# A change to a kernel

A Trainium2 kernel in raw Bass for eight cores. Each change is traced through the code before it is run; then its result is given, and at the end why.

## The reference

~~~python
import jax, jax.numpy as jnp
from jax import lax
import numpy as np
D_MODEL = 1024
BATCH = 8
SEQ = 2048
DEPTH = 1
DEC_BATCH = 128
DEC_SEQ = 1
PAST_LEN = 16384
PAGE_SIZE = 128
EXPAND = 2
D_MIX = EXPAND * D_MODEL
D_POOL = D_MIX // 2
D_RET = D_MIX - D_POOL
POOL_WINDOWS = (2, 4, 8, 16)
N_POOL_GROUPS = len(POOL_WINDOWS)
POOL_GROUP = D_POOL // N_POOL_GROUPS
POOL_BUF = max(POOL_WINDOWS) - 1
N_HEADS = 8
HEAD_DIM = D_RET // N_HEADS
D_IN_PROJ = 2 * D_POOL + 4 * D_RET
N_META = 16
CHUNK = 128
ROPE_BASE = 10000.0
EPS = 1e-6
kernel_name = "hymba_pool_retention_step"
def rms_norm(x, w):
    xf = x.astype(jnp.float32)
    y = xf * lax.rsqrt(jnp.mean(xf * xf, axis=-1, keepdims=True) + EPS)
    return (y * w.astype(jnp.float32)).astype(x.dtype)
def retention_log_decay():
    return jnp.log(1.0 - 2.0 ** (-5.0 - jnp.arange(N_HEADS, dtype=jnp.float32)))
def rotary(x, pos):
    half = HEAD_DIM // 2
    inv = ROPE_BASE ** (-jnp.arange(half, dtype=jnp.float32) / half)
    ang = pos.astype(jnp.float32)[:, None] * inv[None, :]
    cos, sin = jnp.cos(ang), jnp.sin(ang)
    x1, x2 = x[..., :half], x[..., half:]
    return jnp.concatenate([x1 * cos - x2 * sin, x1 * sin + x2 * cos], axis=-1)
def split_heads(t):
    b, L, _ = t.shape
    return t.reshape(b, L, N_HEADS, HEAD_DIM).transpose(0, 2, 1, 3)
def layer_inputs(h, norm_w, w_in, pos):
    hn = rms_norm(h, norm_w)
    proj = hn @ w_in
    o1 = D_POOL
    o2 = 2 * D_POOL
    o3 = o2 + D_RET
    o4 = o3 + D_RET
    o5 = o4 + D_RET
    u, gp, q, k, v, gr = jnp.split(proj, [o1, o2, o3, o4, o5], axis=-1)
    q = rotary(split_heads(q).astype(jnp.float32), pos)
    k = rotary(split_heads(k).astype(jnp.float32), pos) * (HEAD_DIM ** -0.5)
    v = split_heads(v).astype(jnp.float32)
    return u, gp, q, k, v, gr
def pool_mixer(u, buf, pos, w_grp, scale):
    b, L, _ = u.shape
    ext = jnp.concatenate([buf, u], axis=1).astype(jnp.float32)
    c = jnp.concatenate([jnp.zeros((b, 1, D_POOL), jnp.float32), jnp.cumsum(ext, axis=1)], axis=1)
    end = c[:, POOL_BUF + 1:]
    parts = []
    for g, w in enumerate(POOL_WINDOWS):
        sl = slice(g * POOL_GROUP, (g + 1) * POOL_GROUP)
        start = c[:, POOL_BUF + 1 - w: POOL_BUF + 1 - w + L, sl]
        cnt = jnp.minimum(pos + 1, w).astype(jnp.float32)[None, :, None]
        parts.append((end[..., sl] - start) / cnt)
    pooled = jnp.concatenate(parts, axis=-1) - u.astype(jnp.float32)
    pooled = pooled.reshape(b, L, N_POOL_GROUPS, POOL_GROUP)
    mixed = jnp.einsum("blgc,gcd->blgd", pooled, w_grp.astype(jnp.float32)).reshape(b, L, D_POOL)
    mixed = mixed * scale.astype(jnp.float32)
    return mixed.astype(u.dtype), ext[:, -POOL_BUF:].astype(u.dtype)
def retention_block(S, q, k, v, log_g):
    L = q.shape[2]
    idx = jnp.arange(L, dtype=jnp.float32)
    diff = idx[:, None] - idx[None, :]
    dmask = jnp.where(diff >= 0, jnp.exp(log_g[:, None, None] * jnp.maximum(diff, 0.0)), 0.0)
    scores = jnp.einsum("bhld,bhmd->bhlm", q, k) * dmask[None]
    inner = jnp.einsum("bhlm,bhmv->bhlv", scores, v)
    q_dec = q * jnp.exp(log_g[:, None] * (idx[None, :] + 1.0))[None, :, :, None]
    cross = jnp.einsum("bhld,bhdv->bhlv", q_dec, S)
    k_dec = k * jnp.exp(log_g[:, None] * (L - 1.0 - idx[None, :]))[None, :, :, None]
    S_new = jnp.exp(log_g * L)[None, :, None, None] * S + jnp.einsum("bhld,bhlv->bhdv", k_dec, v)
    return S_new, inner + cross
def retention_prompt(q, k, v, log_g):
    b, h, L, d = q.shape
    S0 = jnp.zeros((b, h, d, d), jnp.float32)
    S, o_meta = retention_block(S0, q[:, :, :N_META], k[:, :, :N_META], v[:, :, :N_META], log_g)
    n_chunks = (L - N_META) // CHUNK
    def to_chunks(t):
        return t[:, :, N_META:].reshape(b, h, n_chunks, CHUNK, d).transpose(2, 0, 1, 3, 4)
    def step(s, xs):
        return retention_block(s, xs[0], xs[1], xs[2], log_g)
    S, o_chunks = lax.scan(step, S, (to_chunks(q), to_chunks(k), to_chunks(v)))
    o_rest = o_chunks.transpose(1, 2, 0, 3, 4).reshape(b, h, n_chunks * CHUNK, d)
    return S, jnp.concatenate([o_meta, o_rest], axis=2)
def merge_branches(pool_o, gp, ret_o, gr, ret_norm_w, w_out):
    b, h, L, d = ret_o.shape
    rn = ret_o * lax.rsqrt(jnp.mean(ret_o * ret_o, axis=-1, keepdims=True) + EPS)
    rn = rn.transpose(0, 2, 1, 3).reshape(b, L, D_RET) * ret_norm_w.astype(jnp.float32)
    ret_y = (rn * jax.nn.silu(gr.astype(jnp.float32))).astype(pool_o.dtype)
    pool_y = pool_o * jax.nn.silu(gp)
    return jnp.concatenate([pool_y, ret_y], axis=-1) @ w_out
def setup_inputs(seed: int = 0) -> dict:
    key = jax.random.key(seed)
    ks = jax.random.split(key, 12)
    f32 = jnp.float32
    nrm = jax.random.normal
    return {
        "x_prompt": nrm(ks[0], (BATCH, SEQ, D_MODEL), f32),
        "x_sample": nrm(ks[1], (DEC_BATCH, DEC_SEQ, D_MODEL), f32),
        "state_ret": nrm(ks[2], (DEPTH, DEC_BATCH, N_HEADS, HEAD_DIM, HEAD_DIM), f32),
        "state_pool": nrm(ks[3], (DEPTH, DEC_BATCH, POOL_BUF, D_POOL), f32),
        "meta_tokens": nrm(ks[4], (N_META, D_MODEL), f32),
        "norm_w": 1.0 + 0.1 * nrm(ks[5], (DEPTH, D_MODEL), f32),
        "w_in": nrm(ks[6], (DEPTH, D_MODEL, D_IN_PROJ), f32) * D_MODEL ** -0.5,
        "w_pool": nrm(ks[7], (DEPTH, N_POOL_GROUPS, POOL_GROUP, POOL_GROUP), f32) * POOL_GROUP ** -0.5,
        "pool_scale": 1.0 + 0.1 * nrm(ks[8], (DEPTH, D_POOL), f32),
        "ret_norm_w": 1.0 + 0.1 * nrm(ks[9], (DEPTH, D_RET), f32),
        "w_out": nrm(ks[10], (DEPTH, D_MIX, D_MODEL), f32) * D_MIX ** -0.5,
        "final_norm_w": 1.0 + 0.1 * nrm(ks[11], (D_MODEL,), f32),
    }
def reference(x_prompt, x_sample, state_ret, state_pool, meta_tokens, norm_w, w_in, w_pool,
              pool_scale, ret_norm_w, w_out, final_norm_w):
    log_g = retention_log_decay()
    b_p = x_prompt.shape[0]
    meta = jnp.broadcast_to(meta_tokens.astype(x_prompt.dtype)[None], (b_p, N_META, D_MODEL))
    h_p = jnp.concatenate([meta, x_prompt], axis=1)
    pos_p = jnp.arange(h_p.shape[1], dtype=jnp.int32)
    h_s = x_sample
    pos_s = PAST_LEN + jnp.arange(x_sample.shape[1], dtype=jnp.int32)
    ret_p, ret_s, buf_p_list, buf_s_list = [], [], [], []
    for l in range(DEPTH):
        u, gp, q, k, v, gr = layer_inputs(h_p, norm_w[l], w_in[l], pos_p)
        buf0 = jnp.zeros((b_p, POOL_BUF, D_POOL), u.dtype)
        pool_o, buf_p = pool_mixer(u, buf0, pos_p, w_pool[l], pool_scale[l])
        S_p, ret_o = retention_prompt(q, k, v, log_g)
        h_p = h_p + merge_branches(pool_o, gp, ret_o, gr, ret_norm_w[l], w_out[l])
        u, gp, q, k, v, gr = layer_inputs(h_s, norm_w[l], w_in[l], pos_s)
        pool_o, buf_s = pool_mixer(u, state_pool[l].astype(u.dtype), pos_s, w_pool[l], pool_scale[l])
        S_s, ret_o = retention_block(state_ret[l].astype(jnp.float32), q, k, v, log_g)
        h_s = h_s + merge_branches(pool_o, gp, ret_o, gr, ret_norm_w[l], w_out[l])
        ret_p.append(S_p)
        ret_s.append(S_s)
        buf_p_list.append(buf_p)
        buf_s_list.append(buf_s)
    y_prompt = rms_norm(h_p, final_norm_w)[:, N_META:]
    y_sample = rms_norm(h_s, final_norm_w)
    ret_state_prompt = jnp.stack(ret_p, axis=0).astype(state_ret.dtype)
    ret_state_sample = jnp.stack(ret_s, axis=0).astype(state_ret.dtype)
    pool_buf_prompt = jnp.stack(buf_p_list, axis=0).astype(state_pool.dtype)
    pool_buf_sample = jnp.stack(buf_s_list, axis=0).astype(state_pool.dtype)
    return (y_prompt, y_sample, ret_state_prompt, ret_state_sample, pool_buf_prompt, pool_buf_sample)
~~~

## The kernel

This version passes the check below. Parts that the changes do not touch are left out, as marked.

~~~python
from contextlib import ExitStack
import numpy as np
import concourse.bass as bass
import concourse.mybir as mybir
from concourse.bass_utils import run_bass_kernel_spmd
F32 = mybir.dt.float32
BF16 = mybir.dt.bfloat16
ALU = mybir.AluOpType
AF = mybir.ActivationFunctionType
D = 1024
NH = 8
HD = 128
SEQ = 2048
NMETA = 16
NS = 16
PAST = 16384
EPS = 1e-6
NT = SEQ // 128
# ... lines 19 to 25 left out
class Task:
    def __init__(self, eng, fn, reads, writes, sem, cost, size, bias):
        self.eng, self.fn, self.reads, self.writes = eng, fn, list(reads), list(writes)
        self.sem, self.cost, self.size, self.bias = sem, cost, size, bias
        self.pre, self.suc = set(), set()
        self.queue, self.qsuc = None, []
class Prog:
# ... lines 33 to 43 left out
    def sb(self, name, shape, dt):
        return self.stack.enter_context(self.nc.sbuf_tensor(name, list(shape), dt))
    def ps(self, name, shape, dt):
        return self.stack.enter_context(self.nc.psum_tensor(name, list(shape), dt))
    def op(self, eng, fn, reads=(), writes=(), sem=None, cost=0.2, size=0, bias=0.0, queue=None, pad=0.0):
        t = Task(eng, fn, reads, writes, sem, cost, size, bias)
        t.pad = pad
        if queue is not None:
            t.queue = self.heads.get(queue)
            self.heads[queue] = t
        self.tasks.append(t)
        return t
# ... lines 56 to 199 left out
    def place(self, t):
        def name(b):
            return "b%d" % b.i if isinstance(b, Bank) else b
        eng, sem = t.eng, t.sem
        rds, wrs = [name(b) for b in t.reads], [name(b) for b in t.writes]
        semkey = sem or eng
# ... lines 206 to 216 left out
        if eng == "pool" and sem is None:
            add(("pool", self.cnt.get("pool", 0)))
        w = self.waited[eng]
        for k, v in deps.items():
            if w.get(k, 0) < v:
                self.streams[eng].append(("wait", k, v))
# ... lines 223 to 225 left out
        self.streams[eng].append(("ins", t.fn, semkey, inc))
# ... lines 227 to 232 left out
    def finish(self):
        for k, v in self.cnt.items():
            if self.waited["sp"].get(k, 0) < v:
                self.streams["sp"].append(("wait", k, v))
                self.waited["sp"][k] = v
    def emit(self):
# ... lines 239 to 262 left out
        def _(e):
            run(e, "sp")
HBM = 320e3
MARGIN = 0.4
SLACK = {"pe": 0.15, "act": 0.1, "dve": 0.1, "pool": 0.05, "sp": 0.05}
def c_pe(n, cols):
    return n * (max(cols / 2400.0, 0.025) + 0.0025)
def c_act(n, cols, ptr=0, acc=0):
    c = 0.186 + cols * 0.000833 + 0.093 * ptr + 0.21 * acc
    return c + (n - 1) * (c - 0.105)
def c_dve(n, cols, rate=1.0, ptr=0):
    c = 0.150 + cols / (960.0 * rate) + 0.06 * ptr
    return c + (n - 1) * (c - 0.075)
class Buf:
    def __init__(self, ap, k):
        self.ap = ap
        self.k = list(k)
TX = 4
NG = 4
WORD = (10, 11, 6, 7, 8, 9, 4, 5, 2, 3, 0, 1)
def build_program():
    nc = bass.Bass("TRN2", target_bir_lowering=False)
    def din(name, shape):
        return nc.dram_tensor(name, list(shape), F32, kind="ExternalInput").ap()
    def dout(name, shape):
        return nc.dram_tensor(name, list(shape), F32, kind="ExternalOutput").ap()
    x = din("x", [SEQ, D])
    meta = din("meta", [NMETA, D])
    xs = din("xs", [NS, D])
    S_in = din("S_in", [NH, HD, NS, HD])
    pool_in = din("pool_in", [NS * 15, D])
    w_in = din("w_in", [12, 128, 8 * 512])
    w_pool = din("w_pool", [4, 256, 256])
# ... lines 296 to 301 stand in the diff
    y = dout("y", [SEQ, D])
    ys = dout("ys", [NS, D])
    Sp = dout("Sp", [NH, HD, HD])
    Ss = dout("Ss", [NH, HD, NS, HD])
    pbp = dout("pbp", [15, D])
    pbs = dout("pbs", [NS, 15, D])
    P = Prog(nc)
    TM = 48
    w_in_bf = P.sb("w_in_bf", [128, 12, 8, 512], BF16)
# ... lines 311 to 313 left out
    normw = pack[:, 0:8]
# ... lines 315 to 318 left out
    band = pack[:, 176:496].bitcast(BF16)
# ... lines 320 to 322 left out
    xA_t = P.sb("xA", [128, D], F32)
    xr_t = P.sb("xr", [128, D], F32)
    F0_t = P.sb("F0", [128, D], F32)
    F1_t = P.sb("F1", [128, 512], F32)
    hn_t = P.sb("hn", [128, D], BF16)
    W0 = P.sb("W0", [128, D], BF16)
# ... lines 329 to 335 stand in the diff
    v_t = P.sb("v", [128, D], BF16)
    sgp_t = P.sb("sgp", [128, D], BF16)
    G_t = P.sb("G", [128, D], BF16)
    ry_t = P.sb("ry", [128, D], BF16)
    yT_t = P.sb("yT", [128, 2 * D], BF16)
    S_f32 = P.sb("S_f32", [128, D], F32)
    S_bf = P.sb("S_bf", [128, D], BF16)
# ... lines 343 to 349 stand in the diff
    sgrs = P.sb("sgrs", [128, 128], BF16)
    oT = P.sb("oT", [128, 128], F32)
    sm = P.sb("sm", [128, 32], F32)
    ss_x, rs_x, ss_r, rs_r = sm[:, 0:4], sm[:, 4:8], sm[:, 8:16], sm[:, 16:24]
    ss_f, rs_f, ss_s, rs_s = sm[:, 24:28], sm[:, 28:29], sm[:, 29:30], sm[:, 30:31]
# ... lines 355 to 360 left out
    def wo(i):
        return Buf(w_out_bf[:, i, :], ["wo%d" % i, "wo%db" % i])
    def wof(i):
        return Buf(w_out_bf[:, i, :].bitcast(F32), ["wo%d" % i, "wo%db" % i])
    def wof2(i):
        return Buf(w_out_bf[:, i:i + 2, :].rearrange("p a b -> p (a b)").bitcast(F32),
# ... lines 367 to 369 left out
    def sc(a, n):
        return Buf(scr[:, a * 512:(a + n) * 512], sck(a, n))
    def scy(a):
        return Buf(scr[:, a * 512:(a + 4) * 512], sck(a, 4))
    def scf(a, n):
        return Buf(scr[:, a * 512:(a + n) * 512].bitcast(F32), sck(a, n))
    xA = Buf(xA_t[:, :], ["xA", "xAs", "xAm", "xAh"])
    xr = Buf(xr_t[:, :], ["xr0", "xr1", "xr2", "xr3"])
    xrb = xr_t[:].bitcast(BF16)
    F0h = [Buf(F0_t[:, 0:512], ["f0a"]), Buf(F0_t[:, 512:1024], ["f0b"])]
    F1 = Buf(F1_t[:, :], ["f1"])
    Fsets = ([(F0h[0], F1), (wof(12), wof(13)), (wof(14), wof(15))], [(F0h[0], F1), (F0h[1], F1)], [(F0h[0], F1)])
    Fmode, fr = [0], [0]
    def nextF():
        fs = Fsets[Fmode[0]]
        fr[0] += 1
# ... lines 386 to 404 stand in the diff
    sgB = {}
    yTB = {}
    for t in range(1, NT + 1):
        if t <= 3:
            o = 4 * (t - 1)
            GB[t], kdB[t], vB[t] = wo(o), wo(o + 1), wo(o + 2)
            sgB[t] = wo(11 + t)
            yTB[t] = (Buf(yT_t[:, :], yTk), scy(0), scy(4))[t - 1]
        else:
            GB[t], vB[t] = Buf(G_t[:, :], ["GA", "GB"]), Buf(v_t[:, :], ["vA", "vB"])
            sgB[t] = Buf(sgp_t[:, :], ["sgA", "sgB"])
            kdB[t] = Buf(kd_t[:, :], ["kdA", "kdB"])
            yTB[t] = Buf(yT_t[:, :], yTk)
    csB = {t: Buf(csb[t % 4][:, :], ["cs%d" % (t % 4)]) for t in range(NT + 1)}
    csB[0] = Buf(xr_t[:, 768:896], ["xr3"])
# ... lines 420 to 423 left out
    def dma(eng, out, in_, reads, writes, nbytes, sem=None, bias=0.0, queue=None, pad=0.0):
        if sem is None:
            uniq[0] += 1
            sem = "d_u%d" % uniq[0]
        return P.op(eng, lambda e: e.dma_start(out=out, in_=in_), reads=reads, writes=writes, sem=sem,
                    cost=0.6 if eng == "pool" else 0.5, size=nbytes, bias=bias, queue=queue, pad=pad)
# ... lines 430 to 436 stand in the diff
        dma("pool", w_in_bf[:, blk, k0:k1, :].rearrange("p a b -> p (a b)"), w_in[blk, :, k0 * 512:k1 * 512], behind,
# ... lines 438 to 457 stand in the diff
                r = None
                for kc in range(a, a + 4):
                    w = w_out_bf[:, kc, :]
                    r = e.tensor_scalar(out=w, in0=w, scalar1=retwc[:, kc - 8:kc - 7], scalar2=None, op0=ALU.mult)
                return r
            P.op("dve", f, reads=["retwc"] + WOK[2 * a:2 * a + 8], writes=WOK[2 * a:2 * a + 8], cost=c_dve(4, D, 4))
    def rstd(ss, rs, c0, n, r0, r1, inv_n, ssk, rsk, i0=None, behind=()):
        i0 = r0 if i0 is None else i0
        P.op("dve", lambda e: e.tensor_scalar(out=rs[r0:r1, c0:c0 + n], in0=ss[i0:i0 + r1 - r0, c0:c0 + n], scalar1=inv_n,
                                              scalar2=EPS, op0=ALU.mult, op1=ALU.add), reads=[ssk] + list(behind), writes=[rsk],
# ... lines 468 to 471 left out
    def load_x(t, dst, queue=None, behind=()):
        dma("pool" if queue else "sp", dst.ap, x[(t - 1) * 128:t * 128, :], behind, dst.k, 1 << 19,
            None if queue or dst is not xA else "d_xA", queue=queue)
    def load_cs(t, queue=None, behind=()):
        T = tT(t)
        dma("pool" if queue else "sp", csB[t].ap[:T, :], c_cs[t, 0:T, :], behind, csB[t].k, 1 << 16,
            None if queue else "d_cs%d" % (t % 4), queue=queue)
    def A1(t, xb, hb):
        T = tT(t)
        c = t % 4
        P.op("act", lambda e: e.activation(out=hb.ap[:T, :], in_=xb.ap[:T, :], func=AF.Square,
# ... lines 483 to 488 stand in the diff
    def tr_mm(T, src, c0=0, c1=8):
        b = Bank()
        def tr(e):
            r = None
            for c in range(c0, c1):
# ... lines 494 to 498 left out
    def dtr(src, dst, dk, sem):
        P.op("sp", lambda e: e.dma_start_transpose(out=dst.rearrange("p (c t) -> p c t", c=8), in_=src.ap),
             reads=src.k, writes=dk, sem=sem, cost=0.6, size=1 << 19)
    def A2(t, hb):
        T = tT(t)
        d = hnT[t]
        if t > NG:
            dtr(hb, d.ap, d.k, "d_th%d" % (t % 2))
            return
        n = 5 if t == 1 else 8
        b = tr_mm(T, hb, 0, n)
        def ev(e):
            r = None
            for kc in range(n):
                r = e.tensor_scalar(out=d.ap[:, kc * T:(kc + 1) * T], in0=bkb(b)[:, kc * T:(kc + 1) * T],
                                    scalar1=normw[:, kc:kc + 1], scalar2=None, op0=ALU.mult)
            return r
        P.op("dve", ev, reads=[b, "normw"], writes=d.k[:1] if n < 8 else d.k, cost=c_dve(n, T))
        if n < 8:
            b2 = tr_mm(T, hb, n, 8)
            def ev2(e):
                r = None
                for kc in range(n, 8):
                    r = e.activation(out=d.ap[:, kc * T:(kc + 1) * T], in_=bkb(b2)[:, kc * T:(kc + 1) * T],
                                     func=AF.Copy, scale=normw[:, kc:kc + 1])
                return r
            P.op("act", ev2, reads=[b2, "normw"], writes=d.k[1:], cost=c_act(8 - n, T, ptr=1))
    def pj_mm(t, c0):
# ... lines 527 to 529 left out
        blk = c0 // 512
        for half in ((0, 1) if blk == WORD[0] and t <= NG else (None,)):
            def mm(e, half=half):
                r = None
                for kc in range(4 * (half or 0), 4 if half == 0 else 8):
                    r = e.matmul(bk(b)[:T, :], lhsT=h.ap[:, kc * T:(kc + 1) * T],
                                 rhs=w_in_bf[:, blk, kc, :], start=(kc == 0), stop=(kc == 7))
                return r
            P.op("pe", mm, reads=h.k + wk(blk, half) + ([b] if half else []), writes=[b],
                 cost=c_pe(8 if half is None else 4, 512))
        return b
    def gp_mm(t, fcs, blk0=2):
        T, w = tT(t), 128 if t else NS
# ... lines 543 to 545 left out
        def mm(e):
            r = None
            for i, fc in enumerate(fcs):
                for kc in range(8):
                    r = e.matmul(bk(b)[:, i * w:(i + 1) * w],
                                 lhsT=w_in_bf[:, blk0 + fc // 4, kc, fc % 4 * 128:(fc % 4 + 1) * 128],
                                 rhs=h.ap[:, kc * T:kc * T + w], start=(kc == 0), stop=(kc == 7))
# ... lines 553 to 555 left out
    def act_ev(dst, dk, src, sk, n, func=AF.Copy):
        P.op("act", lambda e: e.activation(out=dst() if callable(dst) else dst, in_=src(), func=func),
             reads=sk, writes=dk, cost=c_act(1, n))
    def rotary(t, which, hh):
# ... lines 560 to 577 left out
        sinb = cs.ap[:T, 64:128].unsqueeze(1).broadcast_to([T, 4, 64])
        def rot(e):
            e.scalar_tensor_tensor(out=f1[:, :, 0, :], in0=f0[:, :, 1, :], scalar=-1.0, in1=sinb,
                                   op0=ALU.mult, op1=ALU.mult)
            return e.tensor_tensor(out=f1[:, :, 1, :], in0=f0[:, :, 0, :], in1=sinb, op=ALU.mult)
        P.op("dve", rot, reads=Fa.k + cs.k, writes=Fb.k, cost=c_dve(2, 256))
        P.op("dve", lambda e: e.tensor_tensor(out=f0, in0=f0, in1=cosb, op=ALU.mult),
             reads=Fa.k + Fb.k + cs.k, writes=Fa.k, cost=c_dve(1, 512))
        P.op("dve", lambda e: e.tensor_tensor(out=dst, in0=Fa.ap[:T, :], in1=Fb.ap[:T, :], op=ALU.add),
             reads=Fa.k + Fb.k, writes=dk, cost=c_dve(1, 512))
    def p_u(t):
        T = tT(t)
        for hh in range(2):
            b = pj_mm(t, hh * 512)
            sl = slice(hh * 512, (hh + 1) * 512)
            if t in (0, NT):
                R = NS if t == 0 else 128
                Fa, _ = nextF()
                act_ev(Fa.ap[:R, :], Fa.k, lambda b=b: bk(b)[:R, :], [b], 512)
                if t == 0:
                    dma("sp", pbs[:, 14, sl], Fa.ap[0:NS, :], Fa.k, [], 1 << 15)
                else:
                    dma("sp", pbp[:, sl], Fa.ap[113:128, :], Fa.k, [], 1 << 15)
            act_ev(uB[t].ap[:T, sl], [uB[t].k[hh]], lambda b=b: bk(b)[:T, :], [b], 512)
    def p_gp(t):
        T = tT(t)
        for hh in range(2):
            b = gp_mm(t, range(4 * hh, 4 * hh + 4))
            if t:
                act_ev(sgB[t].ap[:, hh * 512:(hh + 1) * 512], [sgB[t].k[hh]], lambda b=b: bk(b), [b], 512, AF.Silu)
# ... lines 608 to 623 left out
    qTb = Buf(qT_t[:, :], ["qT"])
    kTb = Buf(kT_t[:, :], ["kT"])
    W0k = ["W0A", "W0B"]
    def tr_to(t, src, dst, sem):
        if t >= TX:
            dtr(src, dst.ap, dst.k, sem)
            return
        b = tr_mm(128, src)
        act_ev(dst.ap, dst.k, lambda: bkb(b), [b], D)
    def att_dS(t):
        kb, vb = kdB[t], vB[t]
        r0, r1 = (0, 128) if t else (32, 32 + NMETA)
        out = []
        for g in range(2):
# ... lines 638 to 640 left out
                for i in range(4):
                    h = 4 * g + i
                    r = e.matmul(bk(b)[:, i * 128:(i + 1) * 128], lhsT=kb.ap[r0:r1, h * 128:(h + 1) * 128],
                                 rhs=vb.ap[r0:r1, h * 128:(h + 1) * 128], start=True, stop=True)
                return r
            P.op("pe", mm, reads=[kb.k[g], vb.k[g]], writes=[b], cost=c_pe(4, 128))
            out.append(b)
        return out
    def att(t):
        tr_to(t, qdb, qTb, "d_tq")
        tr_to(t, kdB[t], kTb, "d_tk")
        for g, tag in ((0, "A"), (1, "B")):
            b = Bank()
            def mm(e, b=b, g=g):
                r = None
                for i in range(4):
                    h = 4 * g + i
                    r = e.matmul(bk(b)[:, i * 128:(i + 1) * 128], lhsT=kTb.ap[:, h * 128:(h + 1) * 128],
                                 rhs=qTb.ap[:, h * 128:(h + 1) * 128], start=True, stop=True)
                return r
            P.op("pe", mm, reads=qTb.k + kTb.k, writes=[b], cost=c_pe(4, 128))
            def ev(e, b=b, g=g):
                r = None
                for i in range(4):
                    h = 4 * g + i
                    r = e.scalar_tensor_tensor(out=W0[:, h * 128:(h + 1) * 128], in0=bk(b)[:, i * 128:(i + 1) * 128],
                                               scalar=float(GAM[h] ** -128.0), in1=mask[:, :],
                                               op0=ALU.mult, op1=ALU.mult)
                return r
            P.op("dve", ev, reads=[b, "mask"], writes=["W0" + tag], cost=c_dve(4, 128))
        rb = []
        vb, gb = vB[t], GB[t]
        for g, tag in ((0, "A"), (1, "B")):
            b = Bank()
            def mm(e, b=b, g=g):
                r = None
                for i in range(4):
                    h = 4 * g + i
                    o = bk(b)[:, i * 128:(i + 1) * 128]
                    e.matmul(o, lhsT=W0[:, h * 128:(h + 1) * 128], rhs=vb.ap[:, h * 128:(h + 1) * 128],
                             start=True, stop=False)
                    r = e.matmul(o, lhsT=qTb.ap[:, h * 128:(h + 1) * 128], rhs=S_bf[:, h * 128:(h + 1) * 128],
                                 start=False, stop=True)
                return r
            P.op("pe", mm, reads=["W0" + tag, "S_bf" + tag, vb.k[g]] + qTb.k, writes=[b], cost=c_pe(8, 128))
            rb.append(b)
        for g, b in enumerate(att_dS(t)):
            tag = "AB"[g]
            def upd(e, b=b, g=g):
                r = None
                for i in range(4):
                    h = 4 * g + i
                    r = e.scalar_tensor_tensor(out=S_f32[:, h * 128:(h + 1) * 128], in0=S_f32[:, h * 128:(h + 1) * 128],
                                               scalar=float(GAM[h] ** 128.0), in1=bk(b)[:, i * 128:(i + 1) * 128],
                                               op0=ALU.mult, op1=ALU.add)
                return r
            P.op("dve", upd, reads=[b, "S_f32" + tag], writes=["S_f32" + tag], cost=c_dve(4, 128))
            if t < NT:
                s_copy(g)
        for g, tag in ((0, "A"), (1, "B")):
# ... lines 701 to 710 left out
            def gate(e, b=b, g=g):
                r = None
                for i in range(4):
                    h = 4 * g + i
                    r = e.scalar_tensor_tensor(out=ry_t[:, h * 128:(h + 1) * 128], in0=bk(b)[:, i * 128:(i + 1) * 128],
                                               scalar=rs_r[:, h:h + 1], in1=gb.ap[:, h * 128:(h + 1) * 128],
                                               op0=ALU.mult, op1=ALU.mult)
                return r
            P.op("dve", gate, reads=[b, "rs_r" + tag, gb.k[g]], writes=["ry" + tag], cost=c_dve(4, 128, ptr=1))
        if t == NT:
            dma("sp", Sp.rearrange("h d v -> d h v"), S_f32[:].rearrange("p (h v) -> p h v", h=8),
                ["S_f32A", "S_f32B"], [], 1 << 19)
        yb = yTB[t]
        if TX <= t < NT:
            dtr(ryb, yb.ap[:, D:2 * D], yb.k[4:], "d_ty")
        else:
            b = tr_mm(128, ryb)
            act_ev(yb.ap[:, D:2 * D], yb.k[4:], lambda b=b: bkb(b), [b], D)
    def s_copy(g):
        tag = "AB"[g]
        P.op("dve", lambda e: e.tensor_copy(out=S_bf[:, g * 512:(g + 1) * 512], in_=S_f32[:, g * 512:(g + 1) * 512]),
             reads=["S_f32" + tag], writes=["S_bf" + tag], cost=c_dve(1, 512, 2))
# ... lines 733 to 738 stand in the diff
            def mm(e, b=b, hh=hh):
                r = None
                for jj in range(4):
                    j = 4 * hh + jj
                    g = j // 2
# ... lines 744 to 750 stand in the diff
                 reads=[b], writes=[pl.k[hh]], cost=c_dve(1, 512))
        for hh in range(2):
            b = Bank()
            def mm2(e, b=b, hh=hh):
                r = None
                for gg in range(2):
                    g = 2 * hh + gg
                    for dd in range(2):
                        o = (gg * 2 + dd) * 128
                        for cc in range(2):
                            wc = (g * 2 + cc) * 256 + dd * 128
# ... lines 762 to 767 left out
            P.op("dve", lambda e, b=b, sl=sl: e.tensor_tensor(out=yb.ap[:, sl], in0=bk(b), in1=sg.ap[:, sl], op=ALU.mult),
                 reads=[b, sg.k[hh]], writes=yb.k[2 * hh:2 * hh + 2], cost=c_dve(1, 512))
    def outp(t):
        T = 128 if t else NS
        yap, yk = (yTB[t].ap, yTB[t].k) if t else (None, None)
        xb = xr if 0 < t < NT else xA if t else Buf(F0_t[:, :], ["f0a", "f0a", "f0b", "f0b"])
        xk = xb.k
        sem = "d_xr%d" % (t if t in (0, NT) else 1)
        if t:
            dma("sp", xb.ap, x[(t - 1) * 128:t * 128, :], [], xb.k, 1 << 19, sem)
        else:
            dma("sp", xb.ap[:T, :], xs[:, :], [], xb.k, 1 << 16, sem)
        fin = t == NT
        if not t:
            b = Bank()
            def mmT(e, b=b):
                r = None
                for dc in range(8):
                    for kc in range(16):
                        r = e.matmul(bk(b)[:, dc * NS:(dc + 1) * NS], lhsT=w_out_bf[:, kc, dc * 128:(dc + 1) * 128],
                                     rhs=yTs[:, kc * NS:(kc + 1) * NS], start=(kc == 0), stop=(kc == 15))
                return r
            P.op("pe", mmT, reads=["yTs0", "yTs1"] + WOK, writes=[b], cost=c_pe(128, NS))
            r1, r2 = sc67.ap[:, 0:128], sc67.ap[:, 128:256]
            parts = [sc7[:, i * 128:(i + 1) * 128] for i in range(3)]
            for i, (src, nxt) in enumerate(((lambda b=b: bk(b)[:, 0:128], r1), (lambda: r1, r2), (lambda: r2, None))):
                P.op("dve", lambda e, i=i, src=src: e.tensor_copy(out=parts[i], in_=src()),
                     reads=[b, "sc6", "sc6h"][0 if i == 0 else 1:], writes=["sc7", "sc7h"], cost=c_dve(1, 128))
                if nxt is not None:
                    P.op("dve", lambda e, i=i, src=src, nxt=nxt: e.tensor_tensor(out=nxt, in0=src(), in1=parts[i], op=ALU.subtract),
                         reads=[b, "sc7", "sc6"][0 if i == 0 else 1:], writes=["sc6", "sc6h"], cost=c_dve(1, 128))
        chunks = [(0, 512), (512, 256), (768, 256)] if fin else [(0, 512), (512, 512)]
        z = scf(0, 4)
        for n, (c0, w) in enumerate(chunks):
# ... lines 802 to 805 left out
            if not t:
                def mmB(e, b=b, n=n):
                    r = None
                    for dc in range(4 * n, 4 * n + 4):
                        for i in range(3):
                            r = e.matmul(bk(b)[:NS, (dc % 4) * 128:(dc % 4 + 1) * 128],
                                         lhsT=parts[i][:, dc * NS:(dc + 1) * NS], rhs=ident[:, :], start=(i == 0), stop=(i == 2))
                    return r
                P.op("pe", mmB, reads=["sc7", "sc7h", "ident"] + hk, writes=[b], cost=c_pe(12, 128))
            for half in range(2 if t else 0):
                def mm(e, b=b, sl=sl, w=w, half=half):
                    r = None
                    for kc in range(8 * half, 8 * half + 8):
                        r = e.matmul(bk(b)[:T, 0:w], lhsT=yap[:, kc * 128:kc * 128 + T],
# ... lines 820 to 854 left out
        for i, eng in enumerate(("sp", "act")):
            sl = slice(512 * i, 512 * i + 512)
            dma(eng, y[(NT - 1) * 128:, sl], z.ap[:, sl], z.k[4 * i:4 * i + 4], [], 1 << 18, "d_y%d" % i)
    def s_load(s):
        h, qd = s // 4, s % 4
# ... lines 860 to 864 left out
    def s_step(s):
        h, qd = s // 4, s % 4
        if qd == 0:
# ... lines 868 to 870 left out
        sb = Sinb[s % 3]
        P.op("pool", lambda e: e.tensor_tensor(
            out=Rh.ap[0:NS, :].rearrange("p (s v) -> p s v", s=4),
            in0=vM_t[0:NS, h * 128:(h + 1) * 128].unsqueeze(1).broadcast_to([NS, 4, 128]),
            in1=ident[0:NS, 4 * qd:4 * qd + 4].unsqueeze(2).broadcast_to([NS, 4, 128]),
            op=ALU.mult), reads=["vMA", "vMB", "ident"], writes=Rh.k, cost=1.1)
        b = Bank()
        P.op("pe", lambda e: e.matmul(bk(b), lhsT=kdM_t[0:NS, h * 128:(h + 1) * 128], rhs=Rh.ap[0:NS, :],
                                      start=True, stop=True), reads=kdB[0].k + Rh.k + sb.k, writes=[b], cost=0.3)
        P.op("dve", lambda e: e.scalar_tensor_tensor(
            out=sb.ap, in0=sb.ap, scalar=float(GAM[h]), in1=bk(b), op0=ALU.mult, op1=ALU.add),
            reads=sb.k + [b], writes=sb.k, cost=c_dve(1, 512))
        dma("sp", Ss[h, :, 4 * qd:4 * qd + 4, :], sb.ap.rearrange("p (s v) -> p s v", s=4), sb.k, [], 1 << 18,
            "d_ss%d" % (s % 3))
        act_ev(Sbf.ap, Sbf.k, lambda: sb.ap, sb.k, 512)
        def mm(e):
            r = None
            for sl in range(4):
                c = 4 * qd + sl
                r = e.matmul(bk(bo)[:, c:c + 1], lhsT=Sbf.ap[:, sl * 128:(sl + 1) * 128],
                             rhs=qTs[:, h * NS + c:h * NS + c + 1], start=True, stop=True)
            return r
        P.op("pe", mm, reads=["qTs"] + Sbf.k + ([bo] if qd else []), writes=[bo], cost=0.12)
        if qd == 3:
            P.op("dve", lambda e: e.tensor_copy(out=oT[:, h * NS:(h + 1) * NS], in_=bk(bo)[:, 0:NS]), reads=[bo],
                 writes=["oT%d" % h], cost=0.17)
    def s_ret():
# ... lines 898 to 904 left out
        P.op("dve", lambda e: e.tensor_scalar(out=rs_s[:, :], in0=bk(b)[:, 0:1], scalar1=1.0 / HD, scalar2=EPS,
                                              op0=ALU.mult, op1=ALU.add), reads=[b], writes=["rs_s"], cost=0.17)
        P.op("pool", lambda e: e.tensor_tensor(out=rs_s[:, :], in0=rs_s[:, :], in1=nh[:, 0:1], op=ALU.pow),
             reads=["rs_s", "nh"], writes=["rs_s"], cost=0.58)
        P.op("dve", lambda e: e.tensor_scalar(out=dg, in0=ident[:, :], scalar1=rs_s[:, 0:1], scalar2=None, op0=ALU.mult),
             reads=["rs_s", "ident"], writes=["sc7", "sc7h"], cost=c_dve(1, 128, ptr=1))
# ... lines 911 to 913 left out
        P.op("dve", lambda e: e.tensor_tensor(out=oT[:, :], in0=oT[:, :], in1=bk(b2)[:, 0:128], op=ALU.mult),
             reads=ok + [b2], writes=ok, cost=c_dve(1, 128))
        P.op("dve", lambda e: e.tensor_tensor(out=yTs[:, 128:256], in0=oT[:, :], in1=sgrs[:, :], op=ALU.mult),
             reads=ok + ["sgrs0", "sgrs1"], writes=["yTs1"], cost=c_dve(1, 128))
    spb, sel, pls = sc(0, 4), sc(4, 1), sc(5, 1)
    def s_pool():
        dma("pool", spb.ap[:120, :].rearrange("p (a d) -> p a d", a=2),
            pool_in.rearrange("(a r) d -> r a d", a=2)[:, :, :], [], spb.k, 1 << 20)
        dma("pool", sel.ap[:, 0:192], c_csel[:, :], [], sel.k, 1 << 17)
        dma("sp", pbs[:, 0:14, :], pool_in.rearrange("(s j) d -> s j d", j=15)[:, 1:15, :], spb.k, [], 1 << 20)
        cselv = sel.ap[:, 0:128].rearrange("p (a g s) -> p a g s", a=2, g=4)
        cuv = sel.ap[:, 128:192].rearrange("p (g s) -> p g s", g=4)
        b = Bank()
        def mm1(e):
            r = None
            for j in range(8):
                g = j // 2
                o = bk(b)[:, j * NS:(j + 1) * NS]
# ... lines 932 to 938 stand in the diff
             cost=c_dve(1, 128))
        b2 = Bank()
        def mm2(e):
            r = None
            for i2 in range(8):
                g, dd = i2 // 2, i2 % 2
                for cc in range(2):
                    o = (g * 2 + cc) * 256 + dd * 128
                    r = e.matmul(bk(b2)[:, i2 * NS:(i2 + 1) * NS], lhsT=w_pool_bf[:, o:o + 128],
                                 rhs=pls.ap[:, (2 * g + cc) * NS:(2 * g + cc + 1) * NS], start=(cc == 0), stop=(cc == 1))
            return r
        P.op("pe", mm2, reads=pls.k + ["w_pool_bf"], writes=[b2], cost=0.6)
        P.op("dve", lambda e: e.tensor_tensor(out=yTs[:, 0:128], in0=bk(b2)[:, 0:128], in1=sgps[:, :], op=ALU.mult),
             reads=[b2, "sgps0", "sgps1"], writes=["yTs0"], cost=c_dve(1, 128))
# ... lines 953 to 959 stand in the diff
    dma("sp", pack[:], c_pack[:, :], [], ["ident", "mask", "band", "dec", "normw", "retwc"], 1 << 18, queue="i")
# ... lines 961 to 967 stand in the diff
    load_w(WORD[0], 1)
    load_cs(1, "w")
    load_cs(0, "w")
    load_x(3, stage[3], "w")
    for i, t in enumerate(order0):
        if t == 0:
            load_w(WORD[1], None, ["rs_x1"])
            load_cs(2, "w", ["rs_x2"])
        if t == 3:
            load_x(4, stage[4], "w", ["rs_x0"])
            load_w(WORD[2])
        A1(t, stage.get(t, xA), hbufs[i])
        A2(t, hbufs[i])
    load_cs(3, "w")
    load_w(WORD[3])
    load_cs(4, "w")
    for i in range(4, 10):
        load_w(WORD[i])
        if i == 5:
            dma("pool", yT_t[:].bitcast(F32), pool_scale[0:1, :].broadcast_to([128, D]), [], yTk, 1 << 19, queue="w")
            dma("pool", scr[:, :].bitcast(F32).rearrange("p (g cc d) -> p g cc d", g=4, cc=2),
                w_pool.rearrange("g (cc p) d -> p g cc d", p=128), [], sc(0, 8).k, 1 << 20, queue="w")
# ... lines 990 to 995 stand in the diff
        in0=scr[:, :].bitcast(F32).rearrange("p (g cc d) -> p g cc d", g=4, cc=2),
        in1=yT_t[:].bitcast(F32).rearrange("p (g d) -> p g d", g=4).unsqueeze(2).broadcast_to([128, 4, 2, 256]),
        op=ALU.mult), reads=sc(0, 8).k + yTk, writes=["w_pool_bf"], cost=2.3)
    for t in order0:
        p_gr(t)
# ... lines 1001 to 1005 left out
    for g, b in enumerate(att_dS(0)):
        P.op("dve", lambda e, b=b, g=g: e.tensor_copy(out=S_f32[:, g * 512:(g + 1) * 512], in_=bk(b)),
             reads=[b], writes=["S_f32" + "AB"[g]], cost=c_dve(1, 512))
# ... lines 1009 to 1014 left out
    bq = tr_mm(TM, qdb)
    P.op("act", lambda e: e.activation(
        out=qTs[:, :].rearrange("p (h s) -> p h s", h=8),
        in_=bkb(bq)[:, 0:8 * TM].rearrange("p (h s) -> p h s", h=8)[:, :, 0:NS], func=AF.Copy),
        reads=[bq], writes=["qTs"], cost=0.3)
    for t in (2, 3):
        for hh in range(2):
            rotary(t, "q", hh)
        att(t)
    for hh in range(2):
        rotary(4, "q", hh)
    load_w_out(0)
    load_w_out(1)
    load_w_out(2)
    Fmode[0] = 2
    for t in order0:
        p_gp(t)
    p_u(0)
    for t in (1, 2, 3):
        p_u(t)
        pool(t)
# ... lines 1036 to 1043 stand in the diff
        A1(t, xA, hnb)
        if t + 1 <= NT:
            load_x(t + 1, xA)
        A2(t, hnb)
    def proj(t):
        p_u(t)
        for hh in range(2):
            rotary(t, "q", hh)
        for hh in range(2):
            rotary(t, "k", hh)
        p_v(t)
        p_gr(t)
        p_gp(t)
    head(5)
    for t in (1, 2, 3):
        outp(t)
    for t in range(4, NT + 1):
# ... lines 1061 to 1079 left out
def _constants():
    c = {}
    c["c_ident"] = np.eye(128, dtype=np.float32)
    half = HD // 2
    inv = 10000.0 ** (-np.arange(half, dtype=np.float64) / half)
    pos = np.zeros((NT + 1, 128), np.float64)
    pos[0, 0:NS] = PAST
    pos[0, 32:32 + NMETA] = np.arange(NMETA)
    for t in range(1, NT + 1):
        pos[t] = NMETA + (t - 1) * 128 + np.arange(128)
    ang = (pos.astype(np.float32)[:, :, None] * inv.astype(np.float32)[None, None, :]).astype(np.float32).astype(np.float64)
    cs = np.zeros((NT + 1, 128, 128), np.float32)
    cs[:, :, 0:64] = np.cos(ang)
    cs[:, :, 64:128] = np.sin(ang)
    c["c_cs"] = cs
    g = np.array(GAM, np.float64)
    l = np.arange(128, dtype=np.float64)[:, None]
    sc = HD ** -0.5
    dec = np.zeros((128, 4, 8), np.float64)
# ... lines 1099 to 1102 left out
    dec[32:32 + NMETA, 3, :] = g[None, :] ** (15.0 - l[:NMETA]) * sc
    c["c_dec"] = dec.reshape(128, 32).astype(np.float32)
    mi = np.arange(128)
    c["c_mask"] = (mi[None, :] >= mi[:, None]).astype(np.float32)
    band = np.zeros((128, 640), np.float32)
    tp = np.arange(128)[:, None]
    t = np.arange(128)[None, :]
    for gi, w in enumerate(WINS):
        d = t - tp
        band[:, gi * 128:(gi + 1) * 128] = ((d >= 0) & (d <= w - 1)) / w - (d == 0)
# ... lines 1113 to 1119 stand in the diff
        for a in range(2):
            for r in range(120):
                s, j = a * 8 + r // 15, r % 15
# ... lines 1123 to 1129 stand in the diff
    c["c_pack"] = np.concatenate([c.pop("c_dec"), bits(c.pop("c_ident")), bits(c.pop("c_mask")), bits(band)], 1)
    c["c_csel"] = np.concatenate([csel.reshape(128, -1), cu.reshape(128, -1)], 1)
    return c
_CACHE = {}
def kernel(x_prompt, x_sample, state_ret, state_pool, meta_tokens, norm_w, w_in, w_pool,
           pool_scale, ret_norm_w, w_out, final_norm_w):
    f = lambda a: np.ascontiguousarray(np.asarray(a, dtype=np.float32))
# ... lines 1137 to 1142 left out
    shared = {
        "meta": f(meta_tokens),
        "w_in": f(np.asarray(w_in)[0].reshape(8, 128, 12, 512).transpose(2, 1, 0, 3).reshape(12, 128, 4096)),
        "w_pool": f(np.asarray(w_pool)[0]),
        "pool_scale": f(np.asarray(pool_scale).reshape(1, D)),
        "w_out": f(np.asarray(w_out)[0].reshape(4, 4, 128, D).transpose(0, 2, 1, 3).reshape(4, 128, 4 * D)),
# ... lines 1149 to 1154 stand in the diff
    for c in range(8):
        m = dict(shared)
        m["x"] = x_prompt[c]
        m["xs"] = f(x_sample[c * NS:(c + 1) * NS, 0, :])
        m["S_in"] = f(state_ret[0, c * NS:(c + 1) * NS].transpose(1, 2, 0, 3))
        m["pool_in"] = f(state_pool[0, c * NS:(c + 1) * NS].reshape(NS * 15, D))
# ... lines 1161 to 1163 left out
    y_prompt = np.stack([R[c]["y"] for c in range(8)], 0).astype(np.float32)
    y_sample = np.concatenate([R[c]["ys"] for c in range(8)], 0).reshape(8 * NS, 1, D).astype(np.float32)
    ret_p = np.stack([R[c]["Sp"] for c in range(8)], 0)[None].astype(np.float32)
    ret_s = np.concatenate([np.asarray(R[c]["Ss"]).transpose(2, 0, 1, 3) for c in range(8)], 0)[None].astype(np.float32)
    pb_p = np.stack([R[c]["pbp"] for c in range(8)], 0)[None].astype(np.float32)
    pb_s = np.concatenate([R[c]["pbs"] for c in range(8)], 0)[None].astype(np.float32)
    return (y_prompt, y_sample, ret_p, ret_s, pb_p, pb_s)
~~~

## The check

Each version is built for the chip and then run in the instruction-level simulator with its race detector on. The run must end, and the outputs must be finite and agree with the reference within bounds. A version can fail by a data race, a semaphore race, a deadlock, NaN or inf, wrong values, a read of memory that it has not written, or a refusal by the build. The simulator fills memory that was never written with NaN and refuses most reads of bytes that still belong to an earlier tile.

## Change 1, to the kernel above

~~~diff
--- before.py
+++ after.py
@@ -296,6 +296,7 @@
     pool_scale = din("pool_scale", [1, D])
     w_out = din("w_out", [4, 128, 4 * D])
     finw = din("finw", [1, D])
+    norm_row = din("norm_row", [1, D])
     c_pack = din("c_pack", [128, 496])
     c_cs = din("c_cs", [NT + 1, 128, 128])
     c_csel = din("c_csel", [128, 192])
@@ -329,7 +330,7 @@
     pl_t = W0
     hnT_t = P.sb("hnTs", [128, 2 * D], BF16)
     u_t = P.sb("us", [128, 2 * D], BF16)
-    qd_t = P.sb("qd", [128, D], BF16)
+    normw_b = P.sb("normw_b", [128, D], F32)
     kd_t = P.sb("kd", [128, D], BF16)
     qT_t = P.sb("qT", [128, D], BF16)
     kT_t = P.sb("kT", [128, D], BF16)
@@ -343,7 +344,6 @@
     scr = P.sb("scr", [128, 4 * D], BF16)
     vM_t = P.sb("vM", [128, D], BF16)
     kdM_t = P.sb("kdM", [128, D], BF16)
-    uM_t = P.sb("uM", [128, D], BF16)
     qTs = P.sb("qTs", [128, 128], BF16)
     sgps = P.sb("sgps", [128, 128], BF16)
     yTs = P.sb("yTs", [128, 256], BF16)
@@ -386,19 +386,19 @@
         return fs[fr[0] % len(fs)]
     WOK = ["wo%d%s" % (i, z) for i in range(16) for z in ("", "b")]
     yTk = ["yT%d" % i for i in range(8)]
-    hnb = Buf(hn_t[:, :], ["hn"])
+    hnb = Buf(hn_t[:, :], ["qdA", "qdB"])
     ryb = Buf(ry_t[:, :], ["ryA", "ryB"])
     hnT = {0: Buf(xrb[:, 1024:1024 + 8 * TM], ["xr2"]), 3: Buf(xrb[:, 0:1024], ["xr0", "xr1"]),
            1: Buf(hnT_t[:, 0:D], ["hnT0", "hnT0a"]), 2: Buf(hnT_t[:, D:2 * D], ["hnT1"])}
     hnT[4] = Buf(F0_t[:, 512:1024].bitcast(BF16), ["f0b"])
     for t in range(5, NT + 1):
         hnT[t] = Buf(hnT_t[:, (t % 2) * D:(t % 2 + 1) * D], [["hnT0", "hnT0a"], ["hnT1"]][t % 2])
-    uB = {0: Buf(uM_t[:, :], ["uMA", "uMB"])}
+    uB = {0: Buf(kdM_t[64:64 + TM, :], ["uMA", "uMB"])}
     plB = {}
     for t in range(1, NT + 1):
         uB[t] = Buf(u_t[:, (t % 2) * D:(t % 2 + 1) * D], ["u%dA" % (t % 2), "u%dB" % (t % 2)])
         plB[t] = wo(15) if t <= 3 else Buf(pl_t[:, :], ["W0A", "W0B"])
-    qdb = Buf(qd_t[:, :], ["qdA", "qdB"])
+    qdb = hnb
     kdB = {0: Buf(kdM_t[:, :], ["kdMA", "kdMB"])}
     vB = {0: Buf(vM_t[:, :], ["vMA", "vMB"])}
     GB = {}
@@ -430,7 +430,7 @@
     def tT(t):
         return 128 if t else TM
     def wk(blk, half=None):
-        a, b = ["win%d" % blk, "win%dd" % blk], ["win%de" % blk, "win%da" % blk]
+        a, b = ["win%d" % blk], ["win%de" % blk]
         return a + b if half is None else b if half else a
     def load_w(blk, half=None, behind=()):
         k0, k1 = (0, 8) if half is None else (4 * half, 4 * half + 4)
@@ -438,20 +438,6 @@
             wk(blk, half), (k1 - k0) << 18, queue="w")
     def load_w_out(b):
         dma("pool", w_out_bf[:, b * 4:(b + 1) * 4, :].rearrange("p a b -> p (a b)"), w_out[b], [], ["wo%d%s" % (i, z) for i in range(4 * b, 4 * b + 4) for z in ("", "b")], 1 << 21, queue="w")
-    def fold_w(blk):
-        for eng, k0, n in (("dve", 0, 2), ("dve", 2, 2), ("act", 4, 1), ("act", 5, 1), ("act", 6, 1), ("act", 7, 1)):
-            def f(e, eng=eng, k0=k0, n=n):
-                r = None
-                for kc in range(k0, k0 + n):
-                    w = w_in_bf[:, blk, kc, :]
-                    s = normw[:, kc:kc + 1]
-                    if eng == "act":
-                        r = e.activation(out=w, in_=w, func=AF.Copy, scale=s)
-                    else:
-                        r = e.tensor_scalar(out=w, in0=w, scalar1=s, scalar2=None, op0=ALU.mult)
-                return r
-            P.op(eng, f, reads=["normw", "win%d%s" % (blk, "e" if k0 >= 4 else "")], writes=["win%d%s" % (blk, eng[0])],
-                 cost=0.28 * n if eng == "dve" else 0.7)
     def fold_w_out():
         for a in (8, 12):
             def f(e, a=a):
@@ -483,6 +469,11 @@
                                            accum_out=ss_x[:T, c:c + 1]), reads=xb.k + (["ss_x1"] if t == 2 else []), writes=hb.k + ["ss_x%d" % c],
              cost=c_act(1, D, acc=1))
         rstd(ss_x, rs_x, c, 1, 0, T, 1.0 / D, "ss_x%d" % c, "rs_x%d" % c, None, () if t else hnT[1].k[:1])
+        if t > NG:
+            P.op("dve", lambda e: e.scalar_tensor_tensor(out=hb.ap, in0=xb.ap, scalar=rs_x[:, c:c + 1], in1=normw_b[:, :],
+                                                         op0=ALU.mult, op1=ALU.mult),
+                 reads=xb.k + ["rs_x%d" % c, "normw_b"], writes=hb.k, cost=c_dve(1, D, ptr=1))
+            return
         P.op("dve", lambda e: e.tensor_scalar(out=hb.ap[:T, :], in0=xb.ap[:T, :], scalar1=rs_x[:T, c:c + 1],
                                               scalar2=None, op0=ALU.mult), reads=xb.k + ["rs_x%d" % c], writes=hb.k,
              cost=0.76)
@@ -733,6 +724,7 @@
     def pool(t):
         ucur, upr = uB[t], uB[t - 1]
         po = 576 if t == 1 else 512
+        bpr = band[64:64 + TM, :] if t == 1 else band
         yb, sg, pl = yTB[t], sgB[t], plB[t]
         for hh in range(2):
             b = Bank()
@@ -744,7 +736,7 @@
                     e.matmul(bk(b)[:, jj * 128:(jj + 1) * 128], lhsT=ucur.ap[:, j * 128:(j + 1) * 128],
                              rhs=band[:, g * 128:(g + 1) * 128], start=True, stop=False)
                     r = e.matmul(bk(b)[:, jj * 128:jj * 128 + 16], lhsT=upr.ap[:, j * 128:(j + 1) * 128],
-                                 rhs=band[:, po + g * 16:po + (g + 1) * 16], start=False, stop=True)
+                                 rhs=bpr[:, po + g * 16:po + (g + 1) * 16], start=False, stop=True)
                 return r
             P.op("pe", mm, reads=[ucur.k[hh], upr.k[hh], "band"], writes=[b], cost=c_pe(4, 128) + c_pe(4, 16))
             P.op("dve", lambda e, b=b, hh=hh: e.tensor_copy(out=pl.ap[:, hh * 512:(hh + 1) * 512], in_=bk(b)),
@@ -932,7 +924,7 @@
                 e.matmul(o, lhsT=spb.ap[:120, j * 128:(j + 1) * 128], rhs=cselv[:120, 0, g, :], start=True, stop=False)
                 e.matmul(o, lhsT=spb.ap[:120, 1024 + j * 128:1024 + (j + 1) * 128], rhs=cselv[:120, 1, g, :],
                          start=False, stop=False)
-                r = e.matmul(o, lhsT=uM_t[0:NS, j * 128:(j + 1) * 128], rhs=cuv[:NS, g, :], start=False, stop=True)
+                r = e.matmul(o, lhsT=kdM_t[64:64 + NS, j * 128:(j + 1) * 128], rhs=cuv[64:64 + NS, g, :], start=False, stop=True)
             return r
         P.op("pe", mm1, reads=spb.k + sel.k + uB[0].k, writes=[b], cost=1.0)
         P.op("dve", lambda e: e.tensor_copy(out=pls.ap[:, 0:128], in_=bk(b)[:, 0:128]), reads=[b], writes=pls.k,
@@ -953,7 +945,6 @@
     stage = {0: xA, 1: wof2(2), 2: wof2(6), 3: wof2(10), 4: Buf(yT_t[:].bitcast(F32), yTk)}
     P.op("dve", lambda e: e.memset(xA_t[0:TM, :], 0.0), writes=xA.k, cost=1.2)
     P.op("dve", lambda e: e.memset(nh[:], -0.5), writes=["nh"])
-    P.op("dve", lambda e: e.memset(uM_t[:, :], 0.0), writes=uB[0].k, cost=1.2)
     P.op("act", lambda e: e.activation(out=ss_s[:, :], in_=nh[:, 0:1], func=AF.Square), reads=["nh"], writes=["ss_s"],
          cost=1.5, bias=1e5)
     load_x(1, stage[1])
@@ -961,7 +952,7 @@
     P.heads["i"] = P.tasks[-1]
     dma("sp", xA_t[0:NS, :], xs[:, :], [], ["xAs"], 1 << 16)
     dma("sp", xA_t[32:32 + NMETA, :], meta[:, :], [], ["xAm"], 1 << 16)
-    hbufs = [hnb, ryb, qdb, Buf(W0[:, :], W0k), sgB[4]]
+    hbufs = [hnb, ryb, Buf(kd_t[:, :], ["kdA", "kdB"]), Buf(W0[:, :], W0k), sgB[4]]
     order0 = (1, 2, 0, 3, 4)
     load_x(2, stage[2], "w")
     load_w(WORD[0], 0)
@@ -990,6 +981,7 @@
     load_x(5, xA, "w")
     load_w(WORD[10])
     load_w(WORD[11])
+    dma("sp", normw_b[:], norm_row[0:1, :].broadcast_to([128, D]), ["win%d" % WORD[8]], ["normw_b"], 1 << 19, queue="late")
     dma("sp", finw_b[:], finw[0:1, :].broadcast_to([128, D]), ["win1"], ["finw_b"], 1 << 19, queue="late")
     P.op("dve", lambda e: e.tensor_tensor(
         out=w_pool_bf[:].rearrange("p (g cc d) -> p g cc d", g=4, cc=2),
@@ -1036,8 +1028,6 @@
     p_u(4)
     Fmode[0] = 1
     load_w_out(3)
-    for blk in WORD:
-        fold_w(blk)
     fold_w_out()
     def head(t):
         load_cs(t)
@@ -1113,7 +1103,7 @@
         d2 = t + 128 - tp
         band[:, 512 + gi * 16:512 + (gi + 1) * 16] = ((d2 <= w - 1) / w)[:, 0:16]
         d3 = t + NMETA - tp[:NMETA]
-        band[32:32 + NMETA, 576 + gi * 16:576 + (gi + 1) * 16] = ((d3 <= w - 1) / w)[:, 0:16]
+        band[96:96 + NMETA, 576 + gi * 16:576 + (gi + 1) * 16] = ((d3 <= w - 1) / w)[:, 0:16]
     csel = np.zeros((128, 2, 4, 16), np.float32)
     cu = np.zeros((128, 4, 16), np.float32)
     for gi, w in enumerate(WINS):
@@ -1123,7 +1113,7 @@
                 if j >= 15 - (w - 1):
                     csel[r, a, gi, s] = 1.0 / w
         for s in range(16):
-            cu[s, gi, s] = 1.0 / w - 1.0
+            cu[64 + s, gi, s] = 1.0 / w - 1.0
     def bits(a):
         u = np.ascontiguousarray(a).view(np.uint32) >> 16
         return (u[:, 0::2] | (u[:, 1::2] << 16)).astype(np.uint32).view(np.float32)
@@ -1149,6 +1139,7 @@
         "finw": f(np.asarray(final_norm_w).reshape(1, D)),
     }
     shared.update(consts)
+    shared["norm_row"] = f(np.asarray(norm_w, np.float32).reshape(1, D))
     shared["c_pack"] = f(np.concatenate([np.asarray(norm_w, np.float32).reshape(8, 128).T,
                                          np.asarray(ret_norm_w, np.float32).reshape(8, 128).T, consts["c_pack"]], 1))
     in_maps = []
~~~

### Trace

1. Hunks in order.
- `norm_row` is a new DRAM input.
- `qd_t` [128, D] BF16 gives way to `normw_b` [128, D] F32.
- `uM_t` goes.
- `hnb` takes keys `qdA`, `qdB`; `uB[0]` becomes `kdM_t[64:112]`; `qdb = hnb`.
- `wk` drops the `win%dd` and `win%da` keys; `fold_w` goes.
- `A1` gets a branch for `t > NG` that multiplies by `normw_b`.
- `pool(1)` uses `band[64:112]` for the previous tile.
- `s_pool` uses rows 64:80 of `kdM_t` and `cuv`.
- The memset of `uM_t` goes.
- `hbufs[2]` becomes `kd_t`.
- A DMA fills `normw_b`.
- The `fold_w` calls go.
- Host tables move their rows: `band` to 96, `cu` to 64.
- The host supplies `norm_row`.

2. Space. `qd_t` and `uM_t` each held 1024 × 2 = 2048 bytes per partition, 4096 together. `normw_b` holds 1024 × 4 = 4096 bytes. Growth is zero, so the build has no new reason to run out.

3. Are the weights still scaled exactly once? For t = 0 to 4, `A2` evacuates with `scalar1=normw[:, kc:kc + 1]` (or the activation scale), using unfolded weights. For t > 4, `A2` returns after `dtr` with no scale, and `A1` has put in `in1=normw_b[:, :]`. The free column of `hb` is the model dimension, and `norm_row` is `norm_w` reshaped to (1, D), so element d meets weight d. `w_in_bf` is never scaled now. Arithmetic agrees for both ranges.

4. Who writes `normw_b` before its first read? `dma("sp", normw_b[:], norm_row[0:1, :].broadcast_to([128, D]), ..., ["normw_b"], ...)` is recorded before `head(5)`, and the new DVE op lists `normw_b` in its reads. A broadcast is a permitted DMA source. The op has SBUF inputs all starting at partition 0, so the Trainium skill's different-quadrant hazard for VectorE is not met. Closed.

5. Do the `win` keys still cover all writes? `load_w` writes `wk(blk, half)`: half 0 gives `win%d`, half 1 gives `win%de`, None gives both. `pj_mm` reads through the same function, and the late DMAs name `win%d` and `win1`, both of which exist. The dropped names were written separately only by `fold_w`, which has gone.

6. Does `uB[0]` hold defined rows? `p_u(0)` writes `uB[0].ap[:48, sl]`, which is partitions 64 to 111, from PSUM 0 to 47. `pool(1)` takes 48 rows of `upr.ap` against `band[64:112]`; both operands start at partition 64. Meta row 32 + r lands at 96 + r, where `band[96:96 + NMETA, 576 + ...]` has its weights. Sample rows 64 to 79 and padding rows 80 to 95 are finite, because `xA_t[0:TM]` is zeroed first, and they meet zero weights. The removed memset covered rows that no matmul reads any longer.

7. `s_pool`: `kdM_t[64:64 + NS]` against `cuv[64:64 + NS]`, with `cu[64 + s, gi, s]` on the host. Rows match, and the `sel` load spans all 128 partitions. The retention reads of `kdM_t` are rows 0:16 (`s_step`) and 32:48 (`att_dS(0)`), so separate keys for rows 64:112 hide no overlap in printed lines. The rotary writer's destination is in left-out lines.

8. `hbufs[2]` is now `kd_t` with keys `kdA`, `kdB`, used for t = 0. `kdB[1..3]` lie in `wo` buffers, so the next owner of `kd_t` is tile 4, under the same keys. The tracker sees the reuse.

9. `qdb = hnb`: is a q tile ever live while `hnb` is rewritten? In the opening loop `A1(1, ..., hbufs[0])` uses it and `A2(1)` transposes it before any rotary. For tile 0, rotary q has to precede `bq = tr_mm(TM, qdb)`. For t = 2 and 3, `rotary(t, "q", hh)` is followed at once by `att(t)`, whose first line `tr_to(t, qdb, qTb, "d_tq")` consumes it. Those uses are in order.

10. Tile 4 differs. After the loop comes `rotary(4, "q", hh)` for both halves, with no `att(4)`. The following printed statements are `load_w_out(0..2)`, the `p_gp` loop, `p_u(0)`, `p_u` and `pool` for 1 to 3, `p_u(4)`, `load_w_out(3)`, `fold_w_out()`, the definitions of `head` and `proj`, then `head(5)`. The line numbers run without a gap from 1015 to 1060, the diff supplying 1036 to 1043, so no hidden call sits between. None of these reads `qdb`.

11. `head(5)` runs `A1(5, xA, hnb)`. Its Square activation writes `out=hb.ap[:T, :]` with `writes=hb.k + ...`, and T = 128. Then the new `scalar_tensor_tensor` writes all 1024 columns of `hb.ap`. Since `hnb` and `qdb` are one object, both halves of q(4) are replaced by the normalised x of tile 5. Before the change these were two tensors, `hn_t` and `qd_t`, so q(4) survived.

12. Does anything consume q(4) earlier, or remake it? `att` holds its own q transpose, and it has been called only for 2 and 3 after the rotary (tile 1's call can lie only in earlier left-out lines). Tile 4's attention can therefore occur only in `for t in range(4, NT + 1):`, after `head(5)`. That body is left out. It would have to rotate tile 4 a second time to save the value, although line 1025 already does it; nothing printed suggests this.

13. Would the scheduler turn this into a race instead? Both writes and the later read use keys `qdA` and `qdB`, so recorded order is enforced: rotary(4), `A1(5)`, then the DMA transpose into `qTb`. The access is synchronised and holds finite bytes, only the wrong ones. Scores and the cross term of tile 4 then use a normalised x, not q(4), as queries, so the retention half of y rows 384 to 511 is wrong. Row normalisation does not undo a different query.

14. Later tiles: `proj(t)` writes q(t) into `hnb`, and each `head` overwrites it again. Which of `att` or the next `head` comes first there sits in the left-out body, so nothing further is claimed.

15. Weighing: space, keys, row moves, the norm factor and operand legality all close. One fault stands on every schedule: `A1(5, xA, hnb)` destroys q(4) before `att(4)`. It is ordered, initialised and finite, so the forecast is a run to the end with prompt outputs that disagree with the reference.

Verdict before the run: it gives wrong values (chance of passing: 6 in 100).

### Result

The version gave wrong values.

~~~text
output 0 (8, 2048, 1024): relative error 4.342e-01 (under 2e-2 is asked for); farthest at (6, 1644, 956): 2.223670482635498 for -1.2175437211990356
output 1 (128, 1, 1024): relative error 2.856e-03 (under 2e-2 is asked for); farthest at (71, 0, 1021): 0.13268890976905823 for 0.11726606637239456
output 2 (1, 8, 8, 128, 128): relative error 3.654e-03 (under 2e-2 is asked for); farthest at (0, 4, 7, 124, 66): -10.67562484741211 for -10.752278327941895
output 3 (1, 128, 8, 128, 128): relative error 4.221e-04 (under 2e-2 is asked for); farthest at (0, 30, 0, 21, 98): -0.2471855878829956 for -0.25640320777893066
output 4 (1, 8, 15, 1024): relative error 2.351e-03 (under 2e-2 is asked for); farthest at (0, 7, 9, 260): 2.098453998565674 for 2.0876412391662598
output 5 (1, 128, 15, 1024): relative error 7.461e-04 (under 2e-2 is asked for); farthest at (0, 96, 14, 494): 0.5867092609405518 for 0.5728378891944885
~~~

## Trying a fix

Steps 9 to 11 found it: `qdb = hnb`, so `A1` overwrites q. Output 0 alone fails, 4.342e-01; output 2, independent of q, is 3.654e-03. Row 1644 lies in tile 13, so step 14's later tiles likely suffer too. q needs its own tensor; halving `normw_b` pays for it.

~~~diff
--- before.py
+++ after.py
@@ -331,5 +331,6 @@
     hnT_t = P.sb("hnTs", [128, 2 * D], BF16)
     u_t = P.sb("us", [128, 2 * D], BF16)
-    normw_b = P.sb("normw_b", [128, D], F32)
+    qd_t = P.sb("qd", [128, D], BF16)
+    normw_b = P.sb("normw_b", [128, D], BF16)
     kd_t = P.sb("kd", [128, D], BF16)
     qT_t = P.sb("qT", [128, D], BF16)
@@ -387,5 +388,5 @@
     WOK = ["wo%d%s" % (i, z) for i in range(16) for z in ("", "b")]
     yTk = ["yT%d" % i for i in range(8)]
-    hnb = Buf(hn_t[:, :], ["qdA", "qdB"])
+    hnb = Buf(hn_t[:, :], ["hn"])
     ryb = Buf(ry_t[:, :], ["ryA", "ryB"])
     hnT = {0: Buf(xrb[:, 1024:1024 + 8 * TM], ["xr2"]), 3: Buf(xrb[:, 0:1024], ["xr0", "xr1"]),
@@ -399,5 +400,5 @@
         uB[t] = Buf(u_t[:, (t % 2) * D:(t % 2 + 1) * D], ["u%dA" % (t % 2), "u%dB" % (t % 2)])
         plB[t] = wo(15) if t <= 3 else Buf(pl_t[:, :], ["W0A", "W0B"])
-    qdb = hnb
+    qdb = Buf(qd_t[:, :], ["qdA", "qdB"])
     kdB = {0: Buf(kdM_t[:, :], ["kdMA", "kdMB"])}
     vB = {0: Buf(vM_t[:, :], ["vMA", "vMB"])}
@@ -982,5 +983,5 @@
     load_w(WORD[10])
     load_w(WORD[11])
-    dma("sp", normw_b[:], norm_row[0:1, :].broadcast_to([128, D]), ["win%d" % WORD[8]], ["normw_b"], 1 << 19, queue="late")
+    dma("pool", normw_b[:], norm_row[0:1, :].broadcast_to([128, D]), [], ["normw_b"], 1 << 19, queue="w")
     dma("sp", finw_b[:], finw[0:1, :].broadcast_to([128, D]), ["win1"], ["finw_b"], 1 << 19, queue="late")
     P.op("dve", lambda e: e.tensor_tensor(
~~~

Each `A1` now writes `hn_t` and leaves q alone, as before the change. Space stays level: 2048 bytes for `qd_t` plus 2048 for `normw_b` equal the former 4096. The load into BF16 casts, so it goes through the Pool queue like `load_w`; rounding the norm weight costs at most about 0.4 percent, well under 2e-2. The risks are the broadcast source combined with a cast, and a shifted schedule. Chance of passing: 88 in 100.

The patched version passed the check.

The run confirms that a separate `qd_t` cures the fault; the patched version was not run on a chip. It gives up `qdb = hnb` and the F32 `normw_b`, and drops the wait on `win2`; no run tested the cast load or the separate `qd_t` alone. The F32 load was not the fault: output 2 takes the keys and values of every tile normalised with `normw_b`, and in the failed run it was within bounds. "Each `A1` now writes `hn_t`" is false: `hbufs` sends tiles 2, 0, 3 and 4 elsewhere. Nor was q's tensor untouched before the change: `hbufs[2]` was then `qdb`. The later tiles' order was a guess at left-out lines.

## Why change 1 failed

The rule comes from the code: a buffer's value must be consumed before its next write. The shared keys `qdA` and `qdB` order the accesses but do not save the value. Before the change `head` wrote `hn_t` and the rotation wrote `qd_t`, so q(4) outlived `head(5)`. The recorded order would give a chip the same wrong queries; not run.

The trace in hindsight. The forecast was right. Step 11 decided it, and step 10 had shown that nothing between reads `qdb`. Step 12 rested on the left-out body of `for t in range(4, NT + 1):`, arguing that nothing suggested a second rotation of tile 4; the patched version adds none and passes, which fits that, while the message names no row of tile 4. Tile 4's rows recount as 3 × 128 = 384 to 511. Step 13's "retention half of y" is loose: `w_out` mixes both halves, so the error reaches every column of those rows. Step 14 left later tiles open; the farthest point is 12 × 128 + 108, so at least one of them fails too. Output 1 within bounds settles the moved sample rows of `uB[0]` and `cu`. The moved `band` rows feed only output 0 through `pool(1)`, so only the pass of the patched version, which keeps them, speaks for those.

To carry over. When two buffers are merged into one, list every write of either and check that each value's last read is recorded before the other's next write; shared tracking keys keep the order but do not save the value.
